# A change to a kernel

A Trainium2 kernel in Tile for eight cores. Each change is traced through the code before it is run; then its result is given, and at the end why.

## The inputs

From the reference program:

~~~python
D_MODEL = 1024
BATCH = 1
SEQ = 512
DEPTH = 2
N_MIXERS = 2
N_SSD = (DEPTH + 1) // 2
N_GMLP = DEPTH // 2
SSD_EXPAND = 2
SSD_INNER = SSD_EXPAND * D_MODEL
SSD_HEADDIM = 64
SSD_HEADS = SSD_INNER // SSD_HEADDIM
SSD_GROUPS = 8
SSD_STATE = 128
SSD_CONV_DIM = SSD_INNER + 2 * SSD_GROUPS * SSD_STATE
SSD_IN_DIM = 2 * SSD_INNER + 2 * SSD_GROUPS * SSD_STATE + SSD_HEADS
CONV_K = 4
CHUNK = 128
DT_MIN = 0.001
DT_MAX = 0.1
GMLP_INNER = 2 * D_MODEL
GMLP_GROUPS = 16
GMLP_GROUP_DIM = GMLP_INNER // GMLP_GROUPS
GMLP_CHUNK = 128
FFN_DIM = int(math.ceil((8 * D_MODEL / 3) / 256) * 256)
PLE_DIM = 256
RMS_EPS = 1e-6
LN_EPS = 1e-5
kernel_name = 'hybrid_ssd_gmlp_trunk'
_first_inputs = setup_float32
_narrow_inputs = setup_float32
~~~

The reference program's inputs, by name, type and shape, before any split over the cores:

~~~text
x: bfloat16 [1, 512, 1024]
p: bfloat16 [2, 1, 512, 256]
norm_mix: bfloat16 [2, 1024]
norm_ffn: bfloat16 [2, 1024]
ssd_w_in: bfloat16 [1, 1024, 6176]
ssd_conv_w: bfloat16 [1, 4, 4096]
ssd_conv_b: bfloat16 [1, 4096]
ssd_dt_bias: bfloat16 [1, 32]
ssd_a_log: bfloat16 [1, 32]
ssd_d: bfloat16 [1, 32]
ssd_norm_w: bfloat16 [1, 2048]
ssd_w_out: bfloat16 [1, 2048, 1024]
gmlp_w_in: bfloat16 [1, 1024, 4096]
gmlp_b_in: bfloat16 [1, 4096]
gmlp_ln_w: bfloat16 [1, 2048]
gmlp_ln_b: bfloat16 [1, 2048]
gmlp_w_s: bfloat16 [1, 16, 128, 128]
gmlp_b_s: bfloat16 [1, 16, 128]
gmlp_w_out: bfloat16 [1, 2048, 1024]
ffn_w_gate: bfloat16 [2, 1024, 2816]
ffn_w_up: bfloat16 [2, 1024, 2816]
ffn_w_down: bfloat16 [2, 2816, 1024]
ple_w_proj: bfloat16 [2, 256, 1024]
ple_norm: bfloat16 [2, 1024]
ple_gate_norm: bfloat16 [2, 1024]
ple_w_gate: bfloat16 [2, 1024, 1024]
final_norm: bfloat16 [1024]
~~~

## The kernel

This version passes the check below. Parts that the changes do not touch are left out, as marked.

~~~python
from concourse import mybir
import concourse.bass as bass
BF = mybir.dt.bfloat16
HF = mybir.dt.float16
F32 = mybir.dt.float32
ALU = mybir.AluOpType
ACT = mybir.ActivationFunctionType
AX = mybir.AxisListType
G = [list(range(8))]
W8 = ("core_a", "core_b", "hbm")
CHUNKS = (2, 2)
NP = len(CHUNKS)
BUFS = {"esq": 1, "ew": 1, "rws": 1, "sqx": 1, "rwf": 1, "sg": 2, "m1": 2, "dc": 2, "g": 4, "gss": 4, "xd": 4, "wm": 4, "bt": 4, "xe": 3, "gs": 1, "cbm": 4, "gn": 4}
PART_TILES = ("a2s", "nsq", "nhw", "hns", "nrs", "mid", "sg", "hg", "pbase", "prb", "pth", "vv", "bst", "uu", "mv", "lrs", "vn", "gm", "m1", "agg", "ot", "dc")
ROW_TILES = ("esq", "ew", "rws", "rwf", "a2s", "nsq", "nhw", "nrs", "hns", "mid", "sg")
SSD_TILES = ("sqx", "rh", "dtv", "dtn", "cbm", "wm", "xd", "xe", "bt", "sd", "g", "y1", "gs", "gss", "gn")
def dims(q):
    return CHUNKS[q], 128 * CHUNKS[q], 16 * CHUNKS[q], sum(CHUNKS[:q])
HOP = {"PE": 0.2, "DVE": 0.13, "ACT": 0.13, "POOL": 0.13}
class Steps:
    def __init__(self):
        self.free = {"PE": 0.3, "DVE": 0.3, "ACT": 0.3, "POOL": 1.3, "DMA": 1.2}
        self.writes, self.live, self.done = {}, [], {}
        self.end, self.cols, self.filler, self.cur = 0.0, {}, None, None
        self.slots, self.held = {"a": [0.0] * 4, "t": [0.0] * 2, "s": [0.0] * 2}, {}
    def pe_rate(self, t):
        k = int((t + 8.6) / 3.4133)
        if self.cols.get(k - 1, 0) < 3060:
            return 1200.0
        return 2400.0 if self.cols.get(k - 2, 0) < 3060 else 1950.0
    def span(self, ap):
        dims = ap.ap
        width = dims[0][0] or 1
        lo = ap.offset % width if isinstance(ap.offset, int) else 0
        return lo, lo + sum((n - 1) * st for st, n in dims[1:]) + 1
    def ready(self, ap):
        lo, hi = self.span(ap)
        w = self.writes.get(ap.name, {})
        if (lo, hi) in w:
            return w[lo, hi]
        return max((t for (a, b), t in w.items() if a < hi and b > lo), default=0.0)
    def note(self, eng, op, outs, ins):
        n = outs[0].free_size()
# ... lines 44 to 58 left out
        self.free[eng] = t + dur
        done = t + dur + HOP[eng]
        self.end = max(self.end, done)
# ... lines 62 to 69 left out
    def alloc(self, tag, name, reads):
        if self.slots[tag]:
            self.slots[tag].remove(min(self.slots[tag]))
        self.held[name] = [tag, reads]
    def move(self, dst, src, nbytes, rate, lat, after=0.0):
        t = max(self.free["DMA"], after)
        if src is not None:
            t = max(t, self.ready(src) + 0.35)
            self.free["POOL"] = max(self.free["POOL"], self.ready(src)) + 0.1
        self.free["DMA"] = t + nbytes / rate
        self.end = max(self.end, self.free["DMA"] + lat)
        self.writes.setdefault(dst.name, {})[self.span(dst)] = self.free["DMA"] + lat
    def add(self, gen, prio, eng="PE", ready=0.0):
        self.live.append([gen, prio, ready, eng, None])
    def spawn(self, gen, eng, prio=0.5):
        self.add(gen, prio, eng, self.end)
    def fire(self, name, at=None):
        self.done[name] = self.end if at is None else at
    def start(self, th):
        t = max(th[2], self.free[th[3] if th[3] in self.free else "PE"])
        if th[3] not in self.free:
            for tag in th[3][2:]:
                t = max(t, min(self.slots[tag], default=1e9))
        return t
    def run(self):
        while self.live:
# ... lines 96 to 118 left out
class Engine:
    def __init__(self, steps, real, eng):
        self.steps, self.real, self.eng, self.last = steps, real, eng, None
    def __getattr__(self, op):
        f = getattr(self.real, op)
        def call(*a, **k):
            r = f(*a, **k)
            self.last = r
            if op in ("dma_start", "partition_id", "preload_act_table", "preload_act_table_set", "memset", "affine_select"):
                return r
            aps = [x for x in list(a) + [v for n, v in k.items() if n not in ("out", "accum_out")] if hasattr(x, "free_size")]
            outs = [k[n] for n in ("out", "accum_out") if n in k]
            if "out" not in k:
                outs, aps = [aps[0]] + outs, aps[1:]
            self.steps.note(self.eng, op, outs, aps)
            return r
        return call
def input_shard_spec():
    return {
        "ssd_dt_bias": (None, W8),
        "ssd_a_log": (None, W8),
# ... lines 140 to 151 left out
def kernel(tc, ins, outs):
    nc = tc.nc
    E = Steps()
    V, S, P, T = (Engine(E, r, e) for r, e in ((nc.vector, "DVE"), (nc.scalar, "ACT"), (nc.gpsimd, "POOL"), (nc.tensor, "PE")))
    out = outs[0]
    def dep(later, earlier):
        tc.add_manual_dep(
            later.ins,
            earlier.ins.name,
            mybir.DependencyInfo(mybir.DependencyClass.Sync, mybir.DependencyReason.DATA),
            reason="issue order",
        )
# ... lines 164 to 167 left out
    ):
# ... lines 169 to 172 left out
        class wk:
            @staticmethod
            def tile(shape, dt, name):
                if name == "nrs4":
                    return common.tile(shape, dt, name=name, bufs=1)
                base = name[:-1] if name[:-1] in PART_TILES else name
                bufs = BUFS.get(name, 2) if base == name else CHUNKS.count(int(name[-1])) * BUFS.get(base, 1)
                return (tmp0 if name in SSD_TILES else common if base in ROW_TILES else late_cm[1]).tile(shape, dt, name=name, bufs=bufs)
        early_cm = tc.sbuf_pool(name="early", bufs=1)
        ep = early_cm.__enter__()
        def ct(shape, dt=BF, name=None):
            return pools[-1].tile(shape, dt, name=name)
        def et(shape, dt=BF, name=None):
            return ep.tile(shape, dt, name=name)
        def pt(shape, dt=F32, tag="a", name="pa", reads=1):
            t = ps.tile(shape, dt, tag=tag, name=name, bufs={"a": 4, "t": 2, "s": 2}[tag])
            E.alloc(tag, t[:].name, reads)
            return t
        xr = et([128, 4, 1024], name="xr")
        xin = ins["x"][0].rearrange("(j p) d -> p j d", p=128)
# ... lines 193 to 199 left out
        def D(out, in_):
            r = nc.sync.dma_start(out=out, in_=in_)
            n = out.partition_size() * out.free_size() * 2
            run = in_.ap[-1][1] * 2
            E.move(out, None, n, 335e3 if run >= 512 else 180e3, 0.9, E.free["PE"] if E.live else 0.0)
            return r
        vr0 = ct([8, 128], name="vr0")
        vr1 = ct([22, 128], name="vr1")
# ... lines 208 to 256 left out
        def rsqrt(dst, src):
            p, n = src.shape
            P.tensor_tensor(dst, src, mhalf[0:p, 0:n], ALU.pow)
        wg, wu, wd, wpg, wpp = [], [], [], [], []
        def load_ffn(l):
            g = ct([128, 8, 352], name=f"wg{l}")
            d1 = nc.sync.dma_start(out=g[:], in_=ins["ffn_w_gate"][l].rearrange("(k p) c -> p k c", p=128))
            u = ct([128, 8, 352], name=f"wu{l}")
            nc.sync.dma_start(out=u[:], in_=ins["ffn_w_up"][l].rearrange("(k p) c -> p k c", p=128))
            d = ct([128, 3, 1024], name=f"wd{l}")
            nc.sync.dma_start(out=d[:, 0:2, :], in_=ins["ffn_w_down"][l][0:256, :].rearrange("(k p) c -> p k c", p=128))
            nc.sync.dma_start(out=d[0:96, 2, :], in_=ins["ffn_w_down"][l][256:352, :])
            wg.append(g), wu.append(u), wd.append(d)
        def load_ple(l):
            pp = ct([128, 2, 1024], name=f"wpp{l}")
            nc.sync.dma_start(out=pp[:], in_=ins["ple_w_proj"][l].rearrange("(k p) c -> p k c", p=128))
            pg = ct([128, 8, 1024], name=f"wpg{l}")
            for q in range(2):
                nc.sync.dma_start(out=pg[:, 4 * q : 4 * q + 4, :], in_=ins["ple_w_gate"][l].rearrange("(k p) c -> p k c", p=128)[:, 4 * q : 4 * q + 4, :])
            wpp.append(pp), wpg.append(pg)
# ... lines 277 to 289 left out
        for q in range(NP):
            CP, N, NT, c0 = dims(q)
            for s in range(4):
                if s < 2:
                    a2a_d[s, q] = [ct([128, 8, 4 * NT], HF if s == 0 else BF, name=f"a2a{s}_{q}{i}") for i in range(2)]
                    ag_d[s, q] = [ct([128, 8, 4, NT], HF, name=f"ag{s}_{q}{i}") for i in range(2)]
                    shared += [t[:] for t in a2a_d[s, q] + ag_d[s, q]]
                else:
# ... lines 298 to 305 left out
        with tc.collective(replica_groups=G, shared_outs=shared, sems=15 * NP + 4) as cc:
            sems = list(cc.sems)
            def send(dst, src, **kw):
                sem = sems.pop(0)
                n = dst.partition_size() * dst.free_size() * (4 if str(dst.dtype).endswith("32") else 2)
                E.move(dst, src, n, 360e3, 0.45)
                inc = cc.remote_dma_broadcast_einops(dst, src, remote_sem=sem, **kw)
                cc.wait_inc(sem, inc, acquire=[dst])
# ... lines 314 to 317 left out
            def start_fillers(tag):
                pw = pt([128, 256], F32, tag, "pss" if tag == "s" else "pt")
                def filler():
                    T.matmul(pw[:], onesf[:], warm[:], start=True, stop=True)
                E.filler = filler
            identf = ct([128, 128], F32, name="identf")
            V.tensor_copy(identf[:], ident[:])
            identh = ct([128, 128], HF, name="identh")
            V.tensor_copy(identh[:], ident[:])
            nm0 = ct([128, 8], F32, name="nm0")
# ... lines 328 to 337 left out
            def vecs(dst, src):
                n = dst.shape[1]
                pv = pt([128, n], BF, "t", "pt")
                T.transpose(pv[:], src[:], ident[0:n, 0:n])
                S.copy(dst[:], pv[:])
            hnT = et([128, 8, 512], HF, name="hnT")
            pre = et([128, 4, 515], HF, name="pre")
            V.memset(pre[:, :, 0:3], 0.0)
            rsb = et([128, 512], F32, name="rsb")
            ssx = ct([128, 4], F32, name="ssx")
            rsx = ct([128, 4], F32, name="rsx")
            def x_stats(q):
                for j in (2 * q, 2 * q + 1):
                    sqx = wk.tile([128, 1024], BF, name="sqx")
                    S.activation(sqx[:], xr[:, j, :], ACT.Square, accum_out=ssx[:, j : j + 1])
            def x_half(q, ks):
                for k2 in ks:
                    px = pt([128, 2, 256], BF, "t", "pt", 2)
                    for kk in range(2):
                        k = 2 * k2 + kk
                        for jj in range(2):
                            T.transpose(px[:, kk, 128 * jj : 128 * jj + 128], xr[:, 2 * q + jj, 128 * k : 128 * k + 128], ident[:])
                    for kk in range(2):
                        k = 2 * k2 + kk
                        V.tensor_scalar(hnT[:, k, 256 * q : 256 * q + 256], px[:, kk, :], nmix[0][:, k : k + 1], None, ALU.mult)
            def x_rs(q):
                sl = slice(2 * q, 2 * q + 2)
                V.tensor_scalar(rsx[:, sl], ssx[:, sl], 1.0 / 1024, 1e-6, ALU.mult, ALU.add)
                rsqrt(rsx[:, sl], rsx[:, sl])
            def x_rsb(q):
                pb = pt([128, 256], F32, "s", "pss")
                for jj in range(2):
                    T.matmul(pb[:, 128 * jj : 128 * jj + 128], rsx[:, 2 * q + jj : 2 * q + jj + 1].to_broadcast((128, 128)), identf[:], start=True, stop=True)
                S.copy(rsb[:, 256 * q : 256 * q + 256], pb[:])
            dg = et([128, 4, 4, 128], HF, name="dg")
            dD = et([128, 2, 128], HF, name="dD")
            aneg = ct([128, 4], F32, name="aneg")
            def conv_setup():
# ... lines 376 to 394 left out
            def decay_dt():
# ... lines 396 to 399 left out
                v = wk.tile([128, 4, 4], F32, name="dtv")
                na = wk.tile([128, 4, 4], F32, name="dtn")
# ... lines 402 to 405 left out
                S.activation(na[:], na[:], ACT.Ln, bias=1.0)
                return v, na
            def decay_da(v, na):
                V.scalar_tensor_tensor(dt[:], v[:], 0.0, na[:], ALU.max, ALU.add)
                V.tensor_tensor(dab[:], dt[:], bc4(aneg[:]), ALU.mult)
                pm = pt([128, 4, 12], F32, "s", "pss")
                for j in range(4):
                    for i, mt in enumerate((tri, stri, onesf)):
                        T.matmul(pm[:, j, 4 * i : 4 * i + 4], mt[:], dab[:, j, :], start=True, stop=True)
                S.activation(sm[:], pm[:], ACT.Exp)
            def decay_rh(j):
                rh = wk.tile([128, 4, 128], BF, name="rh")
                V.tensor_tensor(
                    rh[:],
                    tri[:].unsqueeze(1).to_broadcast((128, 4, 128)),
                    dab[:, j, :].unsqueeze(2).to_broadcast((128, 4, 128)),
                    ALU.mult,
                )
                return rh
            def decay_lm(j, rh):
                pl = pt([128, 512], F32, "s", "pss")
                T.matmul(pl[:], stri[:], rh[:], start=True, stop=True)
                S.activation(Lm[:, j, :], pl[:], ACT.Exp)
            def aneg_exp():
                S.activation(aneg[:], hv[:, 1, :], ACT.Exp)
            def aneg_neg():
                V.tensor_scalar(aneg[:], aneg[:], -1.0, None, ALU.mult)
            h = ct([128, 8, 64], F32, name="h")
            pT = ct([128, 4, 64], name="pT")
            def own_rows():
# ... lines 436 to 448 left out
                S.copy(pT[:], px[:])
            xbc = et([128, 4, 512], HF, name="xbc")
            sz = et([128, 4, 256], F32, name="sz")
            yT = et([128, 2, 512], HF, name="yT")
            st = et([128, 4, 256], name="st")
            def in_xbc(q, c):
                t0, N = 256 * q, 256
                w = (wx[:, :, 0:128], wx[:, :, 128:256], wb[:], wc[:])[c]
                pp = pt([128, N])
                for k in range(8):
                    T.matmul(pp[:], w[:, k, :], hnT[:, k, t0 : t0 + N], start=k == 0, stop=k == 7)
                return pp
            def pre_evac(q, c, pp):
                V.tensor_tensor(pre[:, c, 3 + 256 * q : 259 + 256 * q], pp[:], rsb[:, 256 * q : 256 * q + 256], ALU.mult)
            def conv(q, c):
# ... lines 464 to 467 left out
                def tail():
                    S.activation(xbc[:, c, t0 : t0 + N], pp[:], ACT.Silu, bias=vec1[:, 16 + c : 17 + c])
                    convs[q] += 1
                    if convs[q] == 4:
                        E.fire(f"conv{q}")
                    return
                    yield
                E.spawn(tail(), "ACT")
            convs = [0, 0]
            def in_z(j):
                pp = pt([128, 256])
                for k in range(8):
                    T.matmul(pp[:], hnT[:, k, 128 * j : 128 * j + 128], wz[:, k, :], start=k == 0, stop=k == 7)
                def tail():
                    S.activation(sz[:, j, :], pp[:], ACT.Silu, scale=rsx[:, j : j + 1])
                    E.fire(f"z{j}")
                    return
                    yield
                E.spawn(tail(), "ACT")
# ... lines 487 to 490 left out
            def state_chain():
                for j in range(3):
                    yield ("PEa", f"xe{j}")
                    pst = pt([128, 256])
                    T.matmul(pst[:], bts[j][:], xes[j][:], start=True, stop=True)
# ... lines 496 to 502 left out
                    if j < 2:
                        yield "POOL"
                        sd = wk.tile([128, 256], F32, name="sd")
                        P.tensor_tensor(h4(sd[:]), h4(st[:, j + 1, :]), hb(sm[:, j + 1, 8:12]), ALU.mult)
            def ssd_chunk(j):
                yield ("PEt", f"conv{j // 2}")
                cs = slice(128 * j, 128 * j + 128)
                B, C = xbc[:, 2, cs], xbc[:, 3, cs]
                ptk = pt([128, 640], HF, "t", "pt", 3)
                pcb = ptk[:, 384:640].bitcast(F32)
                for c in range(3):
# ... lines 514 to 516 left out
                bts[j] = bt = wk.tile([128, 128], BF, name="bt")
                S.copy(bt[:], ptk[:, 256:384])
                yield ("DVE", 0)
                xd = wk.tile([128, 256], BF, name="xd")
                V.tensor_tensor(h4(xd[:]), h4(ptk[:, 0:256]), hb(dt[:, j, :]), ALU.mult)
                cbm = wk.tile([128, 128], BF, name="cbm")
                V.tensor_tensor(cbm[:], pcb, tri[:], ALU.mult)
                yield ("POOL", 0.45)
                if j < 3:
                    xes[j] = xe = wk.tile([128, 256], BF, name="xe")
# ... lines 527 to 529 left out
                wm = wk.tile([128, 4, 128], BF, name="wm")
                V.tensor_tensor(wm[:], Lm[:, j, :].rearrange("p (h l) -> p h l", l=128), cbm[:].unsqueeze(1).to_broadcast((128, 4, 128)), ALU.mult)
                yield ("PEa", f"st{j}") if j else "PEa"
                py = pt([128, 2, 256], reads=2 if j else 1)
                for m in range(2):
                    T.matmul(py[:, 0, 128 * m : 128 * m + 128], xbc[:, m, cs], dD[:, m, :], start=True, stop=False, skip_group_check=True)
                    for hh in (2 * m, 2 * m + 1):
                        T.matmul(py[:, 0, 64 * hh : 64 * hh + 64], wm[:, hh, :], xd[:, 64 * hh : 64 * hh + 64], start=False, stop=True, skip_group_check=True)
                if j > 0:
                    T.matmul(py[:, 1, :], C, st[:, j, :], start=True, stop=True, skip_group_check=True)
                yield ("DVE", f"z{j}")
                g = wk.tile([128, 256], F32, name="g")
                if j > 0:
                    y1 = wk.tile([128, 256], F32, name="y1")
# ... lines 544 to 549 left out
                gs = wk.tile([128, 256], BF, name="gs")
                ss = wk.tile([128, 1], F32, name="gss")
# ... lines 552 to 557 left out
                gn = wk.tile([128, 256], HF, name="gn")
                V.tensor_scalar(gn[:], g[:], ss[:], None, ALU.mult)
                yield "PEt"
                pg = pt([128, 2, 128], HF, "t", "pt", 2)
                for m in range(2):
                    T.transpose(pg[:, m, :], gn[:, 128 * m : 128 * m + 128], identh[:])
# ... lines 564 to 568 left out
            def partial_send(s, q, rows, movs, prio):
                CP, N, NT, c0 = dims(q)
                src = wk.tile([128, 2, 8, 4, NT], HF if s == 0 else BF, f"a2s{CP}")
                per = 512 // N
                left = [4 // per] * 2
                def evac(o2, pp):
                    hf, o = divmod(per * o2, 4)
                    dst = src[:, hf, :, o : o + per, :].rearrange("p s o t -> p o s t")
                    sv = pp[:].rearrange("p o (s t) -> p o s t", t=NT)
                    if o2 % 2:
                        S.copy(dst, sv)
                    else:
                        V.tensor_copy(dst, sv)
                    left[hf] -= 1
                    if not left[hf]:
                        E.spawn(put(hf), "POOL", 0.2)
                    return
                    yield
                def put(hf):
                    send(a2a_d[s, q][hf][:], src[:, hf].rearrange("p s o t -> p s (o t)"), rearrange="R p S f -> S p R f")
                    if hf:
                        E.fire(f"sent{s}{q}", E.free["POOL"])
                        E.fire(f"a2a{s}{q}")
                    return
                    yield
                for o2 in range(8 // per):
                    if o2:
                        yield ("PEa", 0)
                    pp = pt([128, per, N])
                    for oo in range(per):
                        if oo:
                            yield ("PE", 0)
                        o = per * o2 + oo
                        for i, (w, mv) in enumerate(zip(rows, movs)):
                            T.matmul(pp[:, oo, :], w[:, 128 * o : 128 * o + 128], mv, start=i == 0, stop=i == len(movs) - 1)
                    E.spawn(evac(o2, pp), "ACT" if o2 % 2 else "DVE")
                yield ("PE", f"sent{s}{q}")
                E.cur[1] = prio
            def rows_of(q):
                CP, N, NT, c0 = dims(q)
                return h[:, :, 16 * c0 : 16 * c0 + NT]
            def reduce_rows(s, q):
                CP, N, NT, c0 = dims(q)
                yield ("PEa", f"a2a{s}{q}")
                pp = pt([128, 8, NT])
                for hf in range(2):
                    for r in range(8):
                        T.matmul(pp[:, 4 * hf : 4 * hf + 4, :].rearrange("p o t -> p (o t)"), ident[:], a2a_d[s, q][hf][:, r, :], start=r == 0, stop=r == 7, skip_group_check=True)
                yield "DVE"
                hr = rows_of(q)
                V.tensor_tensor(hr, hr, pp[:], ALU.add)
            def square_rows(q):
                CP, N, NT, c0 = dims(q)
                sq = wk.tile([128, 8, NT], BF, name=f"nsq{CP}")
                S.activation(sq[:], rows_of(q), ACT.Square)
                return sq
            def spread(rs, nt, reads=1):
                pb = pt([128, nt], F32, "s", "pss", reads)
                T.matmul(pb[:], rs[:].to_broadcast((nt, 128)), identf[0:nt, 0:nt], start=True, stop=True)
                return pb
            def norm_rs(nt, sq, up=1.0):
                yield "PEs"
                pn = pt([nt, 1], F32, "s", "pss")
                for o in range(8):
                    T.matmul(pn[:], sq[:, o, :], onesf[:, 0:1], start=o == 0, stop=o == 7)
                yield "DVE"
                rs = wk.tile([nt, 1], F32, name="nrs4" if nt == 64 else f"nrs{nt // 16}")
                V.tensor_scalar(rs[:], pn[:], 1.0 / 1024 / up**2, 1e-6 / up**2, ALU.mult, ALU.add)
                yield "POOL"
                rsqrt(rs[:], rs[:])
                return rs
            def norm_send(s, q, w):
                CP, N, NT, c0 = dims(q)
                yield "ACT"
                sq = square_rows(q)
                yield ("DVE", 0)
                hr = rows_of(q)
                hw = wk.tile([128, 8, NT], F32, name=f"nhw{CP}")
                V.tensor_tensor(hw[:], hr, w.unsqueeze(2).to_broadcast((128, 8, NT)), ALU.mult)
                rs = yield from norm_rs(NT, sq)
                yield "PEs"
                pb = spread(rs, NT, 2)
                yield "DVE"
                hn = wk.tile([128, 8, NT], HF, name=f"hns{CP}")
                for hf in range(2):
                    o = slice(4 * hf, 4 * hf + 4)
                    V.tensor_tensor(hn[:, o, :], hw[:, o, :], pb[:].unsqueeze(1).to_broadcast((128, 4, NT)), ALU.mult)
                    yield "POOL"
                    send(ag_d[s, q][hf][:].rearrange("p r o t -> p r (o t)"), hn[:, o, :].rearrange("p o t -> p (o t)"), repeat="R p f -> S p R f")
                    if hf == 0:
                        first = E.end
                        yield ("DVE", 0)
                E.end = first
                E.cur[1] = 2 + s + q / 10
            def ffn(l, s_in, s_out, q):
                CP, N, NT, c0 = dims(q)
                d = ag_d[s_in, q]
                mid = wk.tile([128, 3, N], BF, name=f"mid{CP}")
                def gate(t, M, pp):
                    sg = wk.tile([128, N], F32, name=f"sg{CP}")
                    S.activation(sg[:M, :], pp[:M, :], ACT.Silu)
                    yield ("DVE", f"up{l}{q}{t}")
                    V.tensor_tensor(mid[:M, t, :], sg[:M, :], ups[t][:M, :], ALU.mult)
                    E.fire(f"mid{l}{q}{t}")
                ups = []
                for t in range(3):
                    M = 128 if t < 2 else 96
                    for i, w in enumerate((wg[l], wu[l])):
                        yield "PEa" if t == i == 0 else ("PEa", 0)
                        pp = pt([128, N])
                        for k in range(8):
                            T.matmul(pp[:M, :], w[:, k, 128 * t : 128 * t + M], d[k // 4][:, :, k % 4, :], start=k == 0, stop=k == 7)
                            if k == 3:
                                yield ("PE", 0)
                        if i == 0:
                            E.spawn(gate(t, M, pp), "ACT")
                        else:
                            ups.append(pp)
                            E.fire(f"up{l}{q}{t}")
                rows = [wd[l][:, 0, :], wd[l][:, 1, :], wd[l][0:96, 2, :]]
                movs = [mid[:, 0, :], mid[:, 1, :], mid[0:96, 2, :]]
                yield ("PEa", f"mid{l}{q}2")
                yield from partial_send(s_out, q, rows, movs, q / 10)
            eh = ct([128, 2, 8, 64], F32, name="eh")
            def ple_embed(l):
                pe = pt([128, 8, 64], reads=2)
                for o in range(8):
                    for k in range(2):
                        T.matmul(pe[:, o, :], wpp[l][:, k, 128 * o : 128 * o + 128], pT[:, 2 * l + k, :], start=k == 0, stop=k == 1)
                yield "ACT"
                sq = wk.tile([128, 8, 64], BF, name="esq")
                S.activation(sq[:], pe[:], ACT.Square)
                yield ("DVE", 0.6)
                ew = wk.tile([128, 8, 64], F32, name="ew")
                V.scalar_tensor_tensor(ew[:], pe[:], 0.5, nple[l].unsqueeze(2).to_broadcast((128, 8, 64)), ALU.mult, ALU.mult)
                rs = yield from norm_rs(64, sq)
                yield "PEs"
                pb = spread(rs, 64)
                yield "DVE"
                V.tensor_tensor(eh[:, l, :, :], ew[:], pb[:].unsqueeze(1).to_broadcast((128, 8, 64)), ALU.mult)
                E.fire(f"embed{l}")
            def ple(l, q):
                CP, N, NT, c0 = dims(q)
                hr = rows_of(q)
                e = eh[:, l, :, 16 * c0 : 16 * c0 + NT]
                yield ("DVE", f"embed{l}")
                hg = wk.tile([128, 8, NT], HF, name=f"hg{CP}")
                V.scalar_tensor_tensor(hg[:], hr, 1.0 / 16, nplg[l].unsqueeze(2).to_broadcast((128, 8, NT)), ALU.mult, ALU.mult)
                base = wk.tile([128, 8, NT], F32, name=f"pbase{CP}")
                rb = wk.tile([128, NT], F32, name=f"prb{CP}")
                def side():
                    sq = square_rows(q)
                    rs = yield from norm_rs(NT, sq)
                    yield "PEs"
                    pb = spread(rs, NT)
                    yield "DVE"
                    V.tensor_copy(rb[:], pb[:])
                    E.fire(f"rb{l}{q}")
                    yield "POOL"
                    P.tensor_tensor(base[:], hr, e, ALU.add)
                    E.fire(f"base{l}{q}")
                E.add(side(), q / 10 - 0.05, "ACT", E.cur[2])
                yield "PEa"
                pp = pt([128, 8, NT])
                for o in range(8):
                    for k in range(8):
                        T.matmul(pp[:, o, :], wpg[l][:, k, 128 * o : 128 * o + 128], hg[:, k, :], start=k == 0, stop=k == 7)
                    if o == 3:
                        yield ("PE", 0)
                yield ("DVE", f"rb{l}{q}")
                th = wk.tile([128, 8, NT], F32, name=f"pth{CP}")
                V.tensor_tensor(th[:], pp[:], rb[:].unsqueeze(1).to_broadcast((128, 8, NT)), ALU.mult)
                yield "ACT"
                S.activation(th[:], th[:], ACT.Tanh, scale=8.0)
                yield ("DVE", f"base{l}{q}")
                V.tensor_tensor(th[:], th[:], e, ALU.mult)
                V.tensor_tensor(hr, base[:], th[:], ALU.add)
            wsT = ct([128, 2, 128], name="wsT")
            Cg = ct([128, 2, 128], F32, name="Cg")
            def gmlp_setup():
                yield "PEt"
                pw = pt([128, 2, 128], BF, "t", "pt")
                for g in range(2):
                    T.transpose(pw[:, g, :], wsn[:, g, :], ident[:])
                yield "DVE"
                V.tensor_tensor(wsT[:], pw[:], tri[:].unsqueeze(1).to_broadcast((128, 2, 128)), ALU.mult)
                yield "PEs"
                prs = pt([128, 2, 128], F32, "s", "pss")
                for g in range(2):
                    T.matmul(prs[0:1, g, :], onesf[:, 0:1], wsT[:, g, :], start=True, stop=True)
                yield "DVE"
                rws = wk.tile([1, 2, 2, 128], BF, name="rws")
                rwf = wk.tile([1, 2, 128], F32, name="rwf")
                V.tensor_copy(rwf[:], prs[0:1, :, :])
                yield "DVE"
                V.tensor_copy(rws[:, 0, :, :], rwf[:])
                yield "DVE"
                V.tensor_tensor(rws[:, 1, :, :], rwf[:], rws[:, 0, :, :], ALU.subtract)
                yield "PEs"
                pc = pt([128, 2, 128], F32, "s", "pss")
                for g in range(2):
                    gs = slice(128 * g, 128 * g + 128)
                    T.matmul(pc[:, g, :], lnbr[:, gs], rws[:, 0, g, :], start=True, stop=False)
                    T.matmul(pc[:, g, :], lnbr[:, gs], rws[:, 1, g, :], start=False, stop=False)
                    T.matmul(pc[:, g, :], onesf[0:1, :], bsr[:, g, :], start=False, stop=True)
                yield "DVE"
                V.tensor_copy(Cg[:], pc[:])
            def gmlp(q):
                CP, N, NT, c0 = dims(q)
                d = ag_d[1, q]
                wgi, wgo = gw
                vv = wk.tile([128, CP, 256], F32, name=f"vv{CP}")
                bst = wk.tile([128, CP, 6], F32, name=f"bst{CP}")
                uu = wk.tile([128, 2, N], BF, name=f"uu{CP}")
                def gather(jj):
                    dc = wk.tile([128, 8, 128], HF, name=f"dc{CP}")
                    for hf in range(2):
                        V.tensor_copy(dc[:, 4 * hf : 4 * hf + 4, :].rearrange("p k (r i) -> p k r i", i=16), d[hf][:, :, :, 16 * jj : 16 * jj + 16].rearrange("p r k i -> p k r i"))
                    return dc
                left = [CP]
                def v_tail(jj, pp):
                    S.activation(vv[:, jj, :], pp[:], ACT.Gelu)
                    yield "DVE"
                    V.bn_stats(bst[:, jj, :], vv[:, jj, :])
                    left[0] -= 1
                    if not left[0]:
                        yield "POOL"
                        send(st_d[q][:], bst[:].rearrange("p j s -> p (j s)"), repeat="R p f -> S p R f")
                        E.fire(f"stats{q}")
                def v_part(jj, dc):
                    pp = pt([128, 256])
                    for k in range(8):
                        T.matmul(pp[:], dc[:, k, :], wgi[:, k, 256:512], start=k == 0, stop=False)
                        if k == 3:
                            yield ("PE", 0)
                    T.matmul(pp[:], onesf[0:1, :], bvv[:], start=False, stop=True)
                    E.spawn(v_tail(jj, pp), "ACT")
                def u_tail(g, pu):
                    S.activation(
                        uu[:, g, :].rearrange("p (j r i) -> p r j i", j=CP, i=16),
                        pu[:].rearrange("p (r j i) -> p r j i", j=CP, i=16),
                        ACT.Gelu,
                        bias=vec[:, 64 + g : 65 + g],
                    )
                    E.fire(f"uu{q}{g}")
                    return
                    yield
                def u_part(g):
                    pu = pt([128, N])
                    for k in range(8):
                        T.matmul(pu[:], wgi[:, k, 128 * g : 128 * g + 128], d[k // 4][:, :, k % 4, :], start=k == 0, stop=k == 7)
                        if k == 3:
                            yield ("PE", 0)
                    E.spawn(u_tail(g, pu), "ACT")
                yield "PEa"
                yield from u_part(0)
                yield ("DVE", 0)
                dcs = [gather(jj) for jj in range(CP)]
                for jj in range(CP):
                    yield ("PEa", 0.3)
                    yield from v_part(jj, dcs[jj])
                yield ("PEa", 0)
                yield from u_part(1)
                E.cur[1] = q / 10
                yield ("DVE", f"stats{q}")
                mv = wk.tile([128, CP, 2], F32, name=f"mv{CP}")
                rs = wk.tile([128, CP], F32, name=f"lrs{CP}")
                vn = wk.tile([128, CP, 256], BF, name=f"vn{CP}")
                agg = wk.tile([128, CP, 8, 6], F32, name=f"agg{CP}")
                V.tensor_copy(agg[:], st_d[q][:].rearrange("p r (j s) -> p j r s", s=6))
                for jj in range(CP):
                    V.bn_aggr(mv[:, jj, :], agg[:, jj, :, :].rearrange("p r s -> p (r s)"))
                V.tensor_scalar(rs[:], mv[:, :, 1], 1e-5, None, ALU.add)
                yield "POOL"
                rsqrt(rs[:], rs[:])
                yield "DVE"
                for jj in range(CP):
                    V.tensor_scalar(vn[:, jj, :], vv[:, jj, :], mv[:, jj, 0:1], rs[:, jj : jj + 1], ALU.subtract, ALU.mult)
                gm = wk.tile([128, 2, N], BF, name=f"gm{CP}")
                left2 = [2]
                def m_tail(g, pm):
                    m1 = wk.tile([128, CP, 128], F32, name=f"m1{CP}")
                    V.scalar_tensor_tensor(m1[:], pm[:], vec[:, 66 + g : 67 + g], Cg[:, g, :].unsqueeze(1).to_broadcast((128, CP, 128)), ALU.mult, ALU.add)
                    yield ("DVE", f"uu{q}{g}")
                    V.tensor_tensor(gm[:, g, :], m1[:].rearrange("p j t -> p (j t)"), uu[:, g, :], ALU.mult)
                    left2[0] -= 1
                    if not left2[0]:
                        E.fire(f"gm{q}")
                for g in range(2):
                    yield "PEa" if g == 0 else ("PEa", 0)
                    pm = pt([128, CP, 128])
                    for jj in range(CP):
                        T.matmul(pm[:, jj, :], vn[:, jj, 128 * g : 128 * g + 128], wsT[:, g, :], start=True, stop=True)
                    E.spawn(m_tail(g, pm), "DVE")
                yield ("PEa", f"gm{q}")
                movs = [gm[:, g, :].rearrange("p (j r i) -> p r j i", j=CP, i=16) for g in range(2)]
                yield from partial_send(2, q, [wgo[:, g, :] for g in range(2)], movs, q / 10)
            def final_rows(q):
                CP, N, NT, c0 = dims(q)
                hr = rows_of(q)
                yield "DVE"
                hw = wk.tile([128, 8, NT], HF, name=f"hg{CP}")
                V.scalar_tensor_tensor(hw[:], hr, 1.0 / 64, nfin.unsqueeze(2).to_broadcast((128, 8, NT)), ALU.mult, ALU.mult)
                pf = []
                def turn():
                    for i in range(2):
                        if i:
                            yield ("PEa", 0)
                        pf.append(pt([NT, 512]))
                        for o in range(4):
                            T.matmul(pf[i][:, 128 * o : 128 * o + 128], hw[:, 4 * i + o, :], identh[:], start=True, stop=True)
                    E.fire(f"pf{q}")
                E.spawn(turn(), "PEa", q / 10)
                yield ("ACT", 0)
                sq = square_rows(q)
                rs = yield from norm_rs(NT, sq, 64.0)
                yield ("DVE", f"pf{q}")
                ot = wk.tile([NT, 1024], BF, name=f"ot{CP}")
                V.tensor_scalar(ot[:, 0:512], pf[0][:], rs[:], None, ALU.mult)
                yield ("ACT", 0)
                S.activation(ot[:, 512:1024], pf[1][:], ACT.Copy, scale=rs[:])
                yield "POOL" if q == NP - 1 else ("POOL", f"sent3{q + 1}")
                for j in range(CP):
                    send(fin_d[q, j], ot[16 * j : 16 * j + 16, :], repeat="R p f -> S (R p) f")
                for j in range(CP):
                    c = c0 + j
                    D(out=out[0, 128 * c : 128 * c + 128, :], in_=fin_d[q, j])
            def front():
                x_stats(0)
                aneg_exp()
                x_half(0, (0, 1, 2, 3))
                x_rs(0)
                p0 = [in_xbc(0, 0)]
                x_stats(1)
                x_half(1, (0, 1, 2))
                x_rs(1)
                aneg_neg()
                x_half(1, (3,))
                x_rsb(0)
                vecs(vec1, vr1)
                conv_setup()
                v, na = decay_dt()
                p0.append(in_xbc(0, 1))
                pre_evac(0, 0, p0[0])
                x_rsb(1)
                decay_da(v, na)
                p0.append(in_xbc(0, 2))
                rh = [decay_rh(0), decay_rh(1)]
                pre_evac(0, 1, p0[1])
                decay_lm(0, rh[0])
                p0.append(in_xbc(0, 3))
                decay_lm(1, rh[1])
                pre_evac(0, 2, p0[2])
                rh = [decay_rh(2), decay_rh(3)]
                p1 = [in_xbc(1, 0)]
                decay_lm(2, rh[0])
                pre_evac(0, 3, p0[3])
                decay_lm(3, rh[1])
                S.preload_act_table(ACT.Silu)
                p1.append(in_xbc(1, 1))
                pre_evac(1, 0, p1[0])
                p1.append(in_xbc(1, 2))
                pre_evac(1, 1, p1[1])
                for c in (2, 3, 0, 1):
                    conv(0, c)
                    yield ("PEa", 0)
                start_fillers("s")
                p1.append(in_xbc(1, 3))
                yield "DVE"
                pre_evac(1, 2, p1[2])
                pre_evac(1, 3, p1[3])
                for j in range(2):
                    yield ("PEa", 0)
                    in_z(j)
                for c in (2, 3, 0, 1):
                    yield ("PEa", 0)
                    conv(1, c)
                for j in (2, 3):
                    yield ("PEa", 0)
                    in_z(j)
            left = list(range(NP))
            def part(q):
                CP, N, NT, c0 = dims(q)
                for j in range(c0, c0 + CP):
                    yield ("PEa", f"y{j}")
                movs = [yT[:, m, 128 * c0 : 128 * c0 + N].rearrange("p (j r i) -> p r j i", j=CP, i=16) for m in range(2)]
                yield from partial_send(0, q, [wo[:, m, :] for m in range(2)], movs, q / 10)
                left.remove(q)
                if not left:
                    switch()
                yield ("PE", "own")
                yield from reduce_rows(0, q)
                yield from norm_send(0, q, nffn[0])
                yield from ffn(0, 0, 1, q)
                yield ("PE", "late")
                yield from reduce_rows(1, q)
                yield from ple(0, q)
                yield from norm_send(1, q, nmix[1])
                yield from gmlp(q)
                yield from reduce_rows(2, q)
                yield from norm_send(2, q, nffn[1])
                yield from ffn(1, 2, 3, q)
                E.cur[1] = 4.5 + q / 10 if q < NP - 1 else 0.1
                yield from reduce_rows(3, q)
                yield from ple(1, q)
                yield from final_rows(q)
            def switch():
                early_cm.__exit__(None, None, None)
                tmp_cm.__exit__(None, None, None)
                late_cm.append(tc.sbuf_pool(name="late", bufs=1, reuse_waits="tile"))
                pools.append(late_cm[0].__enter__())
                late_cm.append(pools[-1])
                E.fire("late", E.free["PE"])
                E.add(load_thread(), -2, "PE", E.end)
            def load_thread():
                wgi = ct([128, 8, 512], name="wgi")
                wgo = ct([128, 2, 1024], name="wgo")
                g = ct([128, 8, 352], name="wg1")
                u = ct([128, 8, 352], name="wu1")
                d = ct([128, 3, 1024], name="wd1")
                pp = ct([128, 2, 1024], name="wpp1")
                pg = ct([128, 8, 1024], name="wpg1")
                gw.extend((wgi, wgo))
                wg.append(g), wu.append(u), wd.append(d), wpp.append(pp), wpg.append(pg)
                kp = lambda a: a.rearrange("(k p) c -> p k c", p=128)
                gin = ins["gmlp_w_in"][0]
                jobs = []
                def piece(t, src, step, c=slice(None)):
                    for k in range(0, t.shape[1], step):
                        jobs.append((t[:, k : k + step, c], src[:, k : k + step, :]))
                for c in (256, 0):
                    piece(wgi, kp(gin[:, bass.ds(pid * 256 + 8 * c, 256)]), 4, slice(c, c + 256))
                piece(wgo, kp(ins["gmlp_w_out"][0]), 1)
                piece(pp, kp(ins["ple_w_proj"][1]), 1)
                early = len(jobs)
                for t, n in ((g, "ffn_w_gate"), (u, "ffn_w_up")):
                    piece(t, kp(ins[n][1]), 2)
                piece(d[:, 0:2, :], kp(ins["ffn_w_down"][1][0:256, :]), 1)
                jobs.append((d[0:96, 2, :], ins["ffn_w_down"][1][256:352, :]))
                piece(pg, kp(ins["ple_w_gate"][1]), 1)
                for n, (dst, src) in enumerate(jobs):
                    dep(D(out=dst, in_=src), T.last)
                    if n == early - 1:
                        E.fire("wpp1", E.free["DMA"] + 1)
                    yield ("PE", 1.3)
            def embed_thread():
                yield ("PEt", "y1")
                vecs(vec, vr2)
                yield ("PEt", 0)
                yield from own_rows()
                E.fire("own")
                yield ("PEa", "y3")
                start_fillers("t")
                E.slots["s"].append(E.end)
                E.cur[1] = 0.4
                yield from ple_embed(0)
                E.cur[1] = 2.5
                yield from gmlp_setup()
                yield ("PEa", "wpp1")
                yield from ple_embed(1)
            E.add(front(), 8)
            E.add(state_chain(), 0.9)
            for j in range(4):
# ... lines 1032 to 1039 left out
~~~

## The check

Each version is built for the chip and then run in the instruction-level simulator with its race detector on. The run must end, and the outputs must be finite and agree with the reference within bounds. A version can fail by a data race, a semaphore race, a deadlock, NaN or inf, wrong values, a read of memory that it has not written, or a refusal by the build. The simulator fills memory that was never written with NaN and refuses most reads of bytes that still belong to an earlier tile. Tile gives a tile its slot at its first write; tiles of one tag take their slots in the order in which the code first writes them, while other ready work may be reordered; a deadlock over slots is found when the kernel is built. The race detector takes semaphore waits and drains, with what follows from them, as order. Queue order serves between TensorE's matmuls and transposes, except in the row-tile case below; on another engine it does not order a compute instruction's write after an earlier compute instruction's read, whatever the distance. It also counts as data races, when nothing orders them, two engines on one PSUM bank and 32-partition quadrant, reads included; two matmuls from different row tiles of one tiling mode into one bank and quadrant; and two Pool instructions in which different Q7 cores both read or both write the same 16 partitions, the cores being counted from each operand's start partition. A wait on an engine's compute instruction covers its earlier compute instructions. Most reads of SBUF or PSUM bytes last written under another tensor's name are refused, padding included.

## Change 1, to the kernel above

~~~diff
--- before.py
+++ after.py
@@ -780,11 +780,6 @@
                 vv = wk.tile([128, CP, 256], F32, name=f"vv{CP}")
                 bst = wk.tile([128, CP, 6], F32, name=f"bst{CP}")
                 uu = wk.tile([128, 2, N], BF, name=f"uu{CP}")
-                def gather(jj):
-                    dc = wk.tile([128, 8, 128], HF, name=f"dc{CP}")
-                    for hf in range(2):
-                        V.tensor_copy(dc[:, 4 * hf : 4 * hf + 4, :].rearrange("p k (r i) -> p k r i", i=16), d[hf][:, :, :, 16 * jj : 16 * jj + 16].rearrange("p r k i -> p k r i"))
-                    return dc
                 left = [CP]
                 def v_tail(jj, pp):
                     S.activation(vv[:, jj, :], pp[:], ACT.Gelu)
@@ -795,10 +790,10 @@
                         yield "POOL"
                         send(st_d[q][:], bst[:].rearrange("p j s -> p (j s)"), repeat="R p f -> S p R f")
                         E.fire(f"stats{q}")
-                def v_part(jj, dc):
+                def v_part(jj):
                     pp = pt([128, 256])
                     for k in range(8):
-                        T.matmul(pp[:], dc[:, k, :], wgi[:, k, 256:512], start=k == 0, stop=False)
+                        T.matmul(pp[:], d[k // 4][:, :, k % 4, 16 * jj : 16 * jj + 16], wgi[:, k, 256:512], start=k == 0, stop=False)
                         if k == 3:
                             yield ("PE", 0)
                     T.matmul(pp[:], onesf[0:1, :], bvv[:], start=False, stop=True)
@@ -820,15 +815,12 @@
                         if k == 3:
                             yield ("PE", 0)
                     E.spawn(u_tail(g, pu), "ACT")
-                yield "PEa"
-                yield from u_part(0)
-                yield ("DVE", 0)
-                dcs = [gather(jj) for jj in range(CP)]
                 for jj in range(CP):
-                    yield ("PEa", 0.3)
-                    yield from v_part(jj, dcs[jj])
-                yield ("PEa", 0)
-                yield from u_part(1)
+                    yield "PEa" if jj == 0 else ("PEa", 0)
+                    yield from v_part(jj)
+                for g in range(2):
+                    yield ("PEa", 0)
+                    yield from u_part(g)
                 E.cur[1] = q / 10
                 yield ("DVE", f"stats{q}")
                 mv = wk.tile([128, CP, 2], F32, name=f"mv{CP}")
~~~

### Trace

1. The diff, hunk by hunk.
 - Hunk 1 deletes `gather` and its tile `dc2` (fp16 [128, 8, 128], pool `late`), and with it two DVE copies per `jj` that read `ag_d[1, q]`.
 - Hunk 2: `v_part` loses its `dc` parameter. The stationary operand becomes `d[k // 4][:, :, k % 4, 16 * jj : 16 * jj + 16]`, read straight from `ag_d[1, q]`. Output is still `pp` [128, 256], tag "a".
 - Hunk 3: the issue order was u(0), gathers, v(0), v(1), u(1). It becomes v(0), v(1), u(0), u(1), each behind a "PEa" yield.

2. Indices of the new operand. `CHUNKS` is (2, 2), so `dims(q)` gives CP = 2, N = 256, NT = 32. `ag_d[1, q]` is two tiles [128, 8, 4, 32] in fp16, with row size 1024 elements and strides 128, 32 and 1.
 - First trip, jj = 0, k = 0: tile 0, offset 0, dims [128, 8], [1, 16]. The last element is 7·128 + 15 = 911.
 - Middle trip, jj = 0, k = 5: tile 1, offset 32, last element 943.
 - Last trip, jj = 1, k = 7: tile 1, offset 3·32 + 16 = 112, last element 112 + 896 + 15 = 1023.
 All lie inside the 1024-element row, and only dim 0 steps partitions.

3. Are the values the same as before? The deleted copy set `dc[p, 4*hf + kk, r*16 + i]` from `d[hf][p, r, kk, 16*jj + i]`. The new read with k = 4·hf + kk delivers columns in the order r outer, i inner, so column r·16 + i is the same element in the same dtype. Output partition r·16 + i therefore holds the same token, and `vv[:, jj, :]`, `bst` and the later `vn` keep their meaning. The contraction index p and `wgi[:, k, 256:512]` are untouched.

4. Is a two-dimensional free pattern legal as a stationary operand? It has 8·16 = 128 columns and 128 partitions, the stationary size that `dc[:, k, :]` had. The Trainium skill's SBUF page describes operands as a start address with step and count pairs up to 4-D, and reports stationary bf16 reads with an extra free dimension as measured to follow the pattern. Steps 128 and 1 fit 16 bits, and 2-byte alignment holds at any element. The TensorE page gives fast weight load a column-step range and says chunks may be packed or strided, but does not say how a column order of two dimensions is split into its 32-column chunks. The printed kernel has no other stationary operand with two free dimensions, so some risk of a builder check stays here. Nothing printed shows such a check. The mixed pair fp16 stationary with bf16 moving is the pair `dc` had with `wgi`.

5. Who writes those bytes before the first read, and what wait went with the removed block? `norm_send` issues `send(ag_d[s, q][hf][:]...)` for hf 0 and 1, and each does `cc.wait_inc(sem, inc, acquire=[dst])`. In `part`, `yield from norm_send(1, q, nmix[1])` finishes before `yield from gmlp(q)`, so both waits are traced before v(0). The old first PE reader was `u_part(0)`, which read the same two tiles directly on TensorE. The DVE waits of the gather, on `d` as well as on `dc`, served only to fill `dc`, which is gone. The PE read of `d` is tracked by Tile as the u reads are. That closes unwritten or unordered reads of `d`.

6. Could a remote write overwrite `d` while v still reads it? The allocation for s ≥ 2 is left out, so reuse cannot be named. Even under reuse, a peer's next gather write in this part comes after its `reduce_rows(2, q)`, which needs this core's `partial_send(2, q, ...)`. That send reads `gm`, which needs `vn` from both v results and `uu` from both u results. All reads of `d` by v and u are therefore upstream of it by data. For v the chain runs matmul, `Gelu` into `vv`, the subtraction into `vn`, the `pm` matmuls, `gm`; deleting the copy breaks no link.

7. Are the weights there when v goes first? `for c in (256, 0)` queues columns 256:512 of `wgi` ahead of 0:256: two jobs of four k each, then two more. So the half now needed first is loaded first. The load thread has priority −2 and a job per ("PE", 1.3) step, added in `switch()`. Before `gmlp(0)` lie reduction, norm, the whole ffn, a second exchange, ple and another norm. `wgi, wgo = gw` stood at the same point before. The scheduling body of `run` is left out, so the exact margin is not computable; the new order asks for the early half early and the late half later than before.

8. Can the "a" slots lock up? There are four. Each of v(0), v(1), u(0), u(1) takes one `pt` after its own "PEa" yield: v_part(0) behind `"PEa"`, v_part(1) and both u parts behind `("PEa", 0)`. `E.start` demands a free entry for tag "a". Each tile's only reader is its spawned ACT tail: `v_tail` begins with the `Gelu` and `u_tail` is one `Gelu`, neither waiting on another event first. So each slot frees without any later matmul. `m_tail` reads `pm` before it waits for `uu{q}{g}`, and both u parts are issued before the `stats` yield that precedes `pm`. With both q threads interleaved, the same holds for each.

9. PSUM banks. A half-issued group yields at k = 3, and another thread may then issue matmuls. Tiles get padded to their own bank, so another group's `start` clears no bits of `pp`. The group ends with the bias matmul at `stop=True`, unchanged. ACT reads follow through Tile dependencies.

10. Remaining names. No line printed still calls `gather` or `dcs`; the entries "dc" in `BUFS` and `PART_TILES` are idle strings. Pool `late` shrinks. `E.note` receives an AP with `free_size`, and `span` sums (n−1)·step over any number of dims, so the model handles the new shape. The stats send moves in time, but its semaphore comes from `sems.pop(0)` in trace order. All cores trace the same code, so the numbering stays common, and the count of sends is unchanged.

11. Weighing. No certain fault appears. The riskiest new access is the stationary read of 8 runs of 16 columns from `ag_d[1, q]`. Its values are closed by the index match in step 3 and its order by `cc.wait_inc(sem, inc, acquire=[dst])`. The residual doubt is a builder limit on that pattern. The forecast is that the version passes.

Verdict before the run: it passes the check (chance of passing: 85 in 100).

### Result

The version was refused by the build.

~~~text
AssertionError: matmul: the stationary operand (lhsT) lowers to [[1024, 128], [128, 8], [1, 16]], which must be a [K, M] pattern with exactly one free dimension (got 3 dims including the partition dim); slice or rearrange lhsT so its free dims merge (the compiler back end: "RHS AP can only have one free dimension")
~~~

## Trying a fix

Step 4 left this limit as a doubt. The message prints the lowered stationary operand: 128 partitions at row step 1024, then [128, 8] and [1, 16]. That is `d[k // 4][:, :, k % 4, 16 * jj : 16 * jj + 16]` in `v_part`, the line that replaced the packed `dc[:, k, :]`. Rank step 128 is not 16 times token step 1, so the two free dimensions cannot merge. A repair must give the tokens step 8 inside each rank's 128 elements, since 16 · 8 = 128. Storing each block as (i, j, o) in `norm_send` does that without the gather and leaves the send contiguous. Both readers in `gmlp` must follow; `u_part` then yields columns in (j, r, i) order, the order of `uu`. No other printed stationary operand has two free dimensions.

~~~diff
--- before.py
+++ after.py
@@ -648,10 +648,16 @@
                 rs = yield from norm_rs(NT, sq)
                 yield "PEs"
-                pb = spread(rs, NT, 2)
+                pb = spread(rs, NT, 2 * CP if s == 1 else 2)
                 yield "DVE"
                 hn = wk.tile([128, 8, NT], HF, name=f"hns{CP}")
                 for hf in range(2):
                     o = slice(4 * hf, 4 * hf + 4)
-                    V.tensor_tensor(hn[:, o, :], hw[:, o, :], pb[:].unsqueeze(1).to_broadcast((128, 4, NT)), ALU.mult)
+                    if s == 1:
+                        hx = hn[:, o, :].rearrange("p o t -> p (o t)").rearrange("p (i j o) -> p j o i", j=CP, o=4)
+                        for jj in range(CP):
+                            ts = slice(16 * jj, 16 * jj + 16)
+                            V.tensor_tensor(hx[:, jj, :, :], hw[:, o, ts], pb[:, ts].unsqueeze(1).to_broadcast((128, 4, 16)), ALU.mult)
+                    else:
+                        V.tensor_tensor(hn[:, o, :], hw[:, o, :], pb[:].unsqueeze(1).to_broadcast((128, 4, NT)), ALU.mult)
                     yield "POOL"
                     send(ag_d[s, q][hf][:].rearrange("p r o t -> p r (o t)"), hn[:, o, :].rearrange("p o t -> p (o t)"), repeat="R p f -> S p R f")
@@ -776,5 +782,5 @@
             def gmlp(q):
                 CP, N, NT, c0 = dims(q)
-                d = ag_d[1, q]
+                d = [t[:].rearrange("p r o t -> p (r o t)").rearrange("p (c j o) -> p o j c", j=CP, o=4) for t in ag_d[1, q]]
                 wgi, wgo = gw
                 vv = wk.tile([128, CP, 256], F32, name=f"vv{CP}")
@@ -794,5 +800,5 @@
                     pp = pt([128, 256])
                     for k in range(8):
-                        T.matmul(pp[:], d[k // 4][:, :, k % 4, 16 * jj : 16 * jj + 16], wgi[:, k, 256:512], start=k == 0, stop=False)
+                        T.matmul(pp[:], d[k // 4][:, k % 4, jj, :], wgi[:, k, 256:512], start=k == 0, stop=False)
                         if k == 3:
                             yield ("PE", 0)
@@ -801,6 +807,6 @@
                 def u_tail(g, pu):
                     S.activation(
-                        uu[:, g, :].rearrange("p (j r i) -> p r j i", j=CP, i=16),
-                        pu[:].rearrange("p (r j i) -> p r j i", j=CP, i=16),
+                        uu[:, g, :],
+                        pu[:],
                         ACT.Gelu,
                         bias=vec[:, 64 + g : 65 + g],
@@ -812,5 +818,5 @@
                     pu = pt([128, N])
                     for k in range(8):
-                        T.matmul(pu[:], wgi[:, k, 128 * g : 128 * g + 128], d[k // 4][:, :, k % 4, :], start=k == 0, stop=k == 7)
+                        T.matmul(pu[:], wgi[:, k, 128 * g : 128 * g + 128], d[k // 4][:, k % 4, :, :], start=k == 0, stop=k == 7)
                         if k == 3:
                             yield ("PE", 0)
~~~

The stationary operand becomes one free dimension of 128 columns at step 8, with last offset 4 + 3 + 127 · 8 = 1023. The writes cover all 128 elements of each half, and the send's shape and count stay. `pb` now has four reads when `s` is 1, and its count is raised to match. The remaining risks are a rearrange refusal or a left-out reader of `ag_d[1, q]`; both look small. Chance of passing: 85 in 100.

The patched version passed the check.

The run confirms that the new layout, its two readers and the raised read count of `pb` pass together, though no hunk was tested alone; the patched version was not run on a chip. The patch cures the fault, keeps the gather gone and v ahead of u, and adds two multiplies per `norm_send` when `s` is 1: four writes to `hn` instead of two. The try's "must" holds only for a direct read with each rank's block kept as 128 contiguous elements; packing the columns first, as `gather` did, also meets the rule. No further place to mend shows.

## Why change 1 failed

The deciding rule comes from the message: a matmul's lhsT must be a [K, M] pattern with exactly one free dimension. The moving operand is not held to it, so `u_part` could always read the same tiles with `d[k // 4][:, :, k % 4, :]`. Before the change `gather` protected `v_part`, because it packed the columns into a contiguous row of `dc`.

On a chip. The build refuses this version, so no program exists and nothing reaches a chip.

The trace in hindsight. Step 4 named the right risk but gave it too little weight. It noted that "the printed kernel has no other stationary operand with two free dimensions", and then set against that "Nothing printed shows such a check"; step 11 forecast a pass on that ground. It leaned on the 4-D operand layout of the Trainium skill's SBUF page and on that page's measured stationary reads with an extra dimension. Those measurements describe how the chip walks a pattern; what this build accepts is a separate question, and here the message is stricter.

The printed code pointed the other way. Operands such as `w[:, 128 * o : 128 * o + 128]` and `dc[:, k, :]` are stationary with one free dimension, while patterns with more, such as `d[k // 4][:, :, k % 4, :]`, enter a printed matmul only as moving operands. The deleted `gather` flattened exactly this pattern, a purpose the trace never asked about. Step 2 had the right strides, 128 and 1, yet did not test whether they merge. The patched version shows that the copy was not the only way to meet the rule: the order of elements inside each rank's block can be chosen by the sender so that the columns merge.

To carry over. When a change gives a matmul a new lhsT, for example by removing a copy and feeding in its source, write out the step and count pairs and check that the free dimensions merge into one; a pattern accepted as the moving operand is no evidence for the stationary one.
